# A change to a kernel

A Trainium2 kernel in raw Bass. Each change is traced through the code before it is run; then its result is given, and at the end why.

## The inputs

From the reference program:

~~~python
D_MODEL = 1024
BATCH = 1
SEQ = 512
DEPTH = 1
DEC_BATCH = 8
DEC_SEQ = 1
PAST_LEN = 1024
PAGE_SIZE = 128
LRU_WIDTH = D_MODEL // 2
LRU_BLOCKS = 8
LRU_BLOCK = LRU_WIDTH // LRU_BLOCKS
CONV_WIDTH = 4
LRU_C = 8.0
N_HEADS = 8
N_KV_HEADS = 2
HEAD_DIM = 64
Q_PER_KV = N_HEADS // N_KV_HEADS
ATTN_WIDTH = N_HEADS * HEAD_DIM
KV_WIDTH = N_KV_HEADS * HEAD_DIM
WINDOW = 128
BLOCK = 128
MIX_WIDTH = LRU_WIDTH + ATTN_WIDTH
IN_WIDTH = 2 * LRU_WIDTH + ATTN_WIDTH + 2 * KV_WIDTH
SPLITS = (LRU_WIDTH, 2 * LRU_WIDTH, 2 * LRU_WIDTH + ATTN_WIDTH, 2 * LRU_WIDTH + ATTN_WIDTH + KV_WIDTH)
N_GROUPS = 4
EXPERTS_PER_GROUP = 8
N_EXPERTS = N_GROUPS * EXPERTS_PER_GROUP
TOP_K = 2
D_EXPERT = D_MODEL // 4
DEEPNORM_ALPHA = (2.0 * DEPTH) ** 0.25
DEEPNORM_BETA = (8.0 * DEPTH) ** -0.25
LN_EPS = 1e-5
RMS_EPS = 1e-6
kernel_name = 'hymba_rglru_swa_sink_hier_moe_deepnorm_step'
~~~

The reference program's inputs, by name, type and shape:

~~~text
x_prompt: float32 [1, 512, 1024]
x_sample: float32 [8, 1, 1024]
c_prompt: float32 [1, 1024]
c_sample: float32 [8, 1024]
state_conv: float32 [1, 8, 3, 512]
state_h: float32 [1, 8, 512]
cache_k: float32 [1, 8, 128, 2, 64]
cache_v: float32 [1, 8, 128, 2, 64]
w_ada: float32 [1, 1024, 6144]
b_ada: float32 [1, 6144]
w_in: float32 [1, 1024, 1792]
conv_w: float32 [1, 4, 512]
conv_b: float32 [1, 512]
w_rg_a: float32 [1, 8, 64, 64]
b_rg_a: float32 [1, 8, 64]
w_rg_x: float32 [1, 8, 64, 64]
b_rg_x: float32 [1, 8, 64]
lru_lambda: float32 [1, 512]
sinks: float32 [1, 8]
g_lru: float32 [1, 512]
g_attn: float32 [1, 512]
w_out: float32 [1, 1024, 1024]
ln1_g: float32 [1, 1024]
ln1_b: float32 [1, 1024]
w_group: float32 [1, 1024, 4]
b_group: float32 [1, 4]
w_router: float32 [1, 4, 1024, 8]
b_router: float32 [1, 4, 8]
w_gate: float32 [1, 32, 1024, 256]
w_up: float32 [1, 32, 1024, 256]
w_down: float32 [1, 32, 256, 1024]
ln2_g: float32 [1, 1024]
ln2_b: float32 [1, 1024]
~~~

## The kernel

This version passes the check below. Parts that the changes do not touch are left out, as marked.

~~~python
import concourse.bass as bass
from concourse import mybir
from contextlib import ExitStack
F32 = mybir.dt.float32
BF16 = mybir.dt.bfloat16
I32 = mybir.dt.int32
U32 = mybir.dt.uint32
ALU = mybir.AluOpType
ACT = mybir.ActivationFunctionType
AX = mybir.AxisListType
P = 128
D = 1024
KD = D // P
T = 512
NS = 8
NT = T + NS
TT = T // P
HALF = 256
NC = NS + 1
# ... lines 20 to 27 left out
NG, EPG, NE = 4, 8, 32
DE = 256
NA, NB = EPG, (NE - EPG) // 2
NU = NA + NB
# ... lines 32 to 39 stand in the diff
LATER = LATER_A + LATER_B
ALPHA = 2.0 ** 0.25
LN_EPS = 1e-5
# ... lines 43 to 45 left out
NOWHERE = 1 << 20
# ... lines 47 to 50 left out
def build(nc, A, O):
    ctx = ExitStack()
    with ctx:
        base = (nc.sbuf_base + 63) // 64 * 64
# ... lines 55 to 62 left out
        def row(name, shape, region, off, dt=F32):
            return place(name, shape, at[region] + off, dt)
# ... lines 65 to 74 left out
        def late(name, shape, dt=F32):
            n = 4
            for d in shape[1:]:
                n *= d
            t = row(name, shape, "w", late_at[0], dt)
            late_at[0] += (n + 31) // 32 * 32
            assert late_at[0] <= size["w"]
            return t
        x_tok = row("x_tok", [P, TT + 1, D], "x", 0)
# ... lines 84 to 96 left out
        X = [row("X0", [P, D], "y", 0), row("X1", [P, D], "m", 16384)]
        ln2b = row("ln2b", [P, D], "y", 12288)
        XT = row("XT", [P, KD, P], "y", 8192)
        silu_g = row("silu_g", [P, DE], "w", 24576)
        z = row("z", [P, DE], "w", 25600)
        zT = row("zT", [P, 2, P], "w", 26624)
        yo = row("yo", [P, D], "y", 4096)
# ... lines 104 to 114 left out
        mod = row("mod", [P, 5, D], "m", 0)
        sq = row("sq", [P, FW, NT], "h", 0)
        smod = row("smod", [NS, 4, D], "h", 0)
# ... lines 118 to 142 left out
        rs = row("rs", [P, 264], "r", 96448)
        gb = row("gb", [P, D], "r", 67584)
        EXW = 2 * KD * DE + 2 * D
# ... lines 146 to 154 stand in the diff
        ones_bf = small("ones_bf", [P, P], BF16)
        ones = small("ones", [P, 32])
# ... lines 157 to 180 left out
        st2 = small("st2", [P, TT + 1, 4])
        eps2 = small("eps2", [P, 1])
        hot = small("hot", [P, TT + 1, NE], BF16)
        wt = small("wt", [P, TT + 1, 2])
# ... lines 185 to 190 left out
        uend = late("uend", [P, NU])
        uend_i = late("uend_i", [P, NU], I32)
# ... lines 193 to 195 left out
        sgrid = row("sgrid", [P, NSTEP], "y", 4608)
# ... lines 197 to 211 left out
        place_i = late("place_i", [P, 2, NSTEP], I32)
        arm_i = late("arm_i", [P, NSTEP], I32)
        before = late("before", [P, LATER_A, LATER_B])
# ... lines 215 to 226 stand in the diff
        step_hot = row("step_hot", [P, (TT + 1) * 2, NSTEP], "w", 13312)
        empty = row("empty", [P, NSTEP], "w", 15360)
        later_half = row("later_half", [P, NSTEP], "w", 15616)
# ... lines 230 to 242 stand in the diff
        y_dram = nc.dram_tensor("y_dram", (2 * NT, D), F32).ap()
        def sem(name):
            return ctx.enter_context(nc.semaphore(name))
        c_in, x_in, small_in, kv_in, brow_in, wrg_in = (sem(n) for n in ("c_in", "x_in", "small_in", "kv_in", "brow_in", "wrg_in"))
        ada_in = [sem(f"ada_in{i}") for i in range(4)]
        ada2_in = [sem(f"ada2_in{i}") for i in range(4)]
        win_in = [sem(f"win_in{i}") for i in range(3)]
        wout_in, mod_in, smod_in, lnp_in, wr_in = (sem(n) for n in ("wout_in", "mod_in", "smod_in", "lnp_in", "wr_in"))
        wA_in, wB_in = [sem(f"wA_in{i}") for i in range(ABUF)], [sem(f"wB_in{i}") for i in range(BBUF)]
        dA_in, dB_in = [sem(f"dA_in{i}") for i in range(ABUF)], [sem(f"dB_in{i}") for i in range(BBUF)]
        consts, kz_zero = sem("consts"), sem("kz_zero")
        csil_ready, cT_ps, cT_ready = sem("csil_ready"), sem("cT_ps"), sem("cT_ready")
        xT_ps, xT_v, xT_a, xs_ps = sem("xT_ps"), sem("xT_v"), sem("xT_a"), sem("xs_ps")
        small_ps, small_ready = sem("small_ps"), sem("small_ready")
        ada_used, m_ready, m_stored = sem("ada_used"), sem("m_ready"), sem("m_stored")
        mT_ps, mT_ready = sem("mT_ps"), sem("mT_ready")
# ... lines 259 to 273 left out
        yg_ready, L_ps, A_ps, L_ready, A_used = (sem(n) for n in (
            "yg_ready", "L_ps", "A_ps", "L_ready", "A_used"))
        var_ready, std_ready, norm_ready, xhat_ready, x1_ready, h2_ready = (sem(n) for n in (
            "var_ready", "std_ready", "norm_ready", "xhat_ready", "x1_ready", "h2_ready"))
        h2_stored, x1_stored = [sem("h2_stored0"), sem("h2_stored1")], sem("x1_stored")
        h2T_ps, h2T_v, h2T_a, lgT_ps, lgT_ready, lg_ps = (sem(n) for n in (
            "h2T_ps", "h2T_v", "h2T_a", "lgT_ps", "lgT_ready", "lg_ps"))
        top_ready, top_exp, hot_ready, rank_ps, rows_ready, slot_ready = (sem(n) for n in (
            "top_ready", "top_exp", "hot_ready", "rank_ps", "rows_ready", "slot_ready"))
        place_ps, idx_made, count_ps, steps_ready = (sem(n) for n in (
            "place_ps", "idx_made", "count_ps", "steps_ready"))
        idx_ready = sem("idx_ready")
        X_in = [sem(f"X_in{j}") for j in range(2)]
        XT_ps, XT_v, XT_a, gu_ps, silu_done, z_ready, zT_ps, zT_ready, y_ps, y_v, y_a = (sem(n) for n in (
# ... lines 288 to 299 stand in the diff
        MIX = [(i, t, P if t < TT else NS) for i, t in enumerate([*range(TT - 1), TT, TT - 1])]
        block = ctx.enter_context(nc.Block())
# ... lines 302 to 307 left out
        def _(sp):
            sp.dma_start(crow[0:NS, :], A["c_sample"][:, :]).then_inc(c_in, 16)
            sp.dma_start(crow[NS:NC, :], A["c_prompt"][:, :]).then_inc(c_in, 16)
            wa = A["w_ada"][0].rearrange("(p k) n -> p k n", k=KD)
            for j in range(KD):
                if j == 2:
                    sp.dma_start(x_tok[:, 0:TT, :], A["x_prompt"][0].rearrange("(t p) d -> p t d", p=P)).then_inc(x_in, 16)
# ... lines 315 to 359 left out
            for n, i in enumerate((2, 4, 3)):
                sp.dma_start(mod[:, n, :], m_dram[NS:NC, i, :].broadcast_to((P, D))).then_inc(mod_in, 16)
            sp.dma_start(mod[:, 3, :], A["ln1_g"].broadcast_to((P, D))).then_inc(mod_in, 16)
            sp.dma_start(mod[:, 4, :], A["ln1_b"].broadcast_to((P, D))).then_inc(mod_in, 16)
# ... lines 364 to 368 left out
            for n, i in enumerate((2, 4, 3)):
                sp.dma_start(smod[:, n, :], m_dram[0:NS, i, :]).then_inc(smod_in, 16)
            sp.wait_ge(O_stored, 2 * TT)
            sp.dma_start(wr[:, :, 0:NG], pair_rows(A["w_group"][0])).then_inc(wr_in, 16)
# ... lines 373 to 383 stand in the diff
            load_b(1, 0)
            sp.wait_ge(lg_ps, 1)
            sp.wait_ge(h2_stored[0], 16 * (TT // 2 + 1))
            sp.wait_ge(h2_stored[1], 16 * (TT // 2))
            load_b(1, 1)
# ... lines 389 to 394 stand in the diff
                    sp.dma_start(to[:, 0:KD * DE], g).then_inc(got, 16)
                    sp.dma_start(to[:, KD * DE:GU], u_).then_inc(got, 16)
# ... lines 397 to 403 left out
            for n in range(LATER):
# ... lines 405 to 416 left out
                for a in range(ABUF):
                    with sp.If(place == a):
                        sp.wait_ge(y_ps, free)
                        later_expert(e, wA[a], (False, True), dA_in[a])
                for b in range(BBUF):
                    with sp.If(place == ABUF + b):
# ... lines 423 to 445 stand in the diff
            def link(ins):
                steps[0] += 1
                ins.then_inc(pool_step, 1)
                pool.wait_ge(pool_step, steps[0])
            def step(ins):
                steps[0] += 1
                ins.then_inc(pool_step, 1)
# ... lines 453 to 466 left out
            pool.affine_select(out=ident[:, :], in_=ident[:, :], compare_op=ALU.not_equal, fill=1.0, base=0,
                               pattern=[[-1, P]], channel_multiplier=1).then_inc(consts, 1)
            step(pool.affine_select(out=mask[:, 0, :], in_=mask[:, 0, :], compare_op=ALU.is_ge, fill=NEG, base=0,
                                    pattern=[[1, P]], channel_multiplier=-1))
            step(pool.affine_select(out=mask[:, 1, :], in_=mask[:, 1, :], compare_op=ALU.is_ge, fill=NEG, base=0,
                                    pattern=[[-1, P]], channel_multiplier=1))
            step(pool.affine_select(out=tri[:, :], in_=tri[:, :], compare_op=ALU.is_gt, fill=0.0, base=0,
                                    pattern=[[1, P]], channel_multiplier=-1))
# ... lines 475 to 501 left out
            def late_bias_and_states():
# ... lines 503 to 508 left out
                rows_ = tails[:, :, :].rearrange("r f p -> r (f p)")
# ... lines 510 to 516 left out
                for n in range(2):
                    pool.dma_start(O[8 + n][0, :, WIN - 1].rearrange("b k d -> b (k d)"), knv[:, n, :]).then_inc(state_done, 16)
# ... lines 519 to 527 left out
            for rows_, n, got in ((mod, P, None), (smod, NS, smod_in)):
                if got is not None:
                    pool.wait_ge(got, 48)
                link(pool.tensor_tensor(gb[0:n, :], rows_[0:n, 1, :], mod[0:n, 4, :], ALU.mult))
                link(pool.tensor_tensor(rows_[0:n, 2, :], rows_[0:n, 2, :], gb[0:n, :], ALU.add))
# ... lines 533 to 539 stand in the diff
            link(pool.tensor_copy(sgrid[:, :], sgrid_i[:, :]))
            link(pool.iota(lanes_i[:, :], pattern=[[1, P]], base=0, channel_multiplier=0))
            link(pool.tensor_copy(lanes_f[:, :], lanes_i[:, :]))
# ... lines 543 to 548 stand in the diff
                pool.wait_ge(consts, 3)
                return values if len(values) > 1 else values[0]
            def first_gather(s):
                pool.indirect_dma_start(X[s][:, :], None, h_dram[:, :], bass.IndirectOffsetOnAxis(ap=idx_all[:, 0, s:s + 1], axis=0),
                                        bounds_check=NT - 1, oob_is_err=False).then_inc(X_in[s], 16)
            def gather(s, j, n):
                pool.tensor_copy(gidx[:, j:j + 1], idx_all[:, 0, bass.ds(s, 1)]).then_inc(idx_ready, 1)
                pool.wait_ge(idx_ready, counted(n + 1))
# ... lines 557 to 569 stand in the diff
                scatter(s)
            first_gather(0)
            first_gather(1)
            with pool.Fori(0, MINSTEP // 4) as i:
                for j in range(4):
# ... lines 575 to 586 stand in the diff
            pool.tensor_tensor(mark[:, :], mark[:, :], mark[:, :], ALU.add).then_inc(experts_done, 1)
        @block.scalar
        def _(act):
            steps = [0]
            def link(ins):
                steps[0] += 1
                ins.then_inc(act_step, 1)
                act.wait_ge(act_step, steps[0])
            act.wait_ge(c_in, 32)
            act.activation(csil[:, :], crow[:, :], ACT.Silu).then_inc(csil_ready, 1)
            act.dma_start(prm[0:16, :], A["conv_w"][0].rearrange("k (f p) -> (k f) p", p=P)).then_inc(small_in, 16)
# ... lines 598 to 723 left out
            def xhat(i, t, n):
# ... lines 725 to 727 left out
                act.activation(x_tok[0:n, t, :], u[0:n, i % 2, :], ACT.Identity, scale=st1[0:n, 2:3],
                               bias=st1[0:n, 3:4]).then_inc(xhat_ready, 1)
            def copy_h2T(i, t, n):
                act.wait_ge(h2T_ps, 2 * i + 2)
                act.activation(h2T[:, 4:8, t * P:t * P + n], B[5][:, :].rearrange("p (k m) -> p k m", m=P)[:, :, 0:n], ACT.Copy).then_inc(h2T_a, 1)
# ... lines 733 to 740 left out
            act.wait_ge(top_ready, 1)
            act.activation(gt[:, 1, :, :], gt[:, 0, :, :], ACT.Exp).then_inc(top_exp, 1)
# ... lines 743 to 752 stand in the diff
                act.activation(zT[:, :, :], B[4][:, 0:2 * P].rearrange("p (k m) -> p k m", m=P), ACT.Copy).then_inc(zT_ready, 1)
# ... lines 754 to 780 stand in the diff
            def link(ins):
                steps[0] += 1
                ins.then_inc(dve_step, 1)
                dve.wait_ge(dve_step, steps[0])
            def step(ins):
                steps[0] += 1
                ins.then_inc(dve_step, 1)
            def settle():
                dve.wait_ge(dve_step, steps[0])
            dve.wait_ge(cT_ps, 1)
            dve.wait_ge(consts, 3)
            dve.tensor_copy(cT[:, :, 0:NC], B[7][:, 0:KD * 16].rearrange("p (k c) -> p k c", c=16)[:, :, 0:NC]).then_inc(cT_ready, 1)
            for k in range(0, KD, 2):
                dve.wait_ge(xT_ps, k + 1)
                dve.tensor_copy(hT[:, k, 0:T], B[k % 4][:, :]).then_inc(xT_v, 1)
# ... lines 796 to 1126 left out
            link(dve.tensor_copy(rank_i[:, 0, :, :], rank[:, :, :]))
            step(dve.tensor_tensor(rank_i[:, 1, :, :], rank_i[:, 0, :, :], shift_i[:, :, :], ALU.arith_shift_right))
            link(dve.scalar_tensor_tensor(out=base_of[:, :, :], in0=rank[:, :, :], scalar=float(LANE), in1=base_of[:, :, :],
# ... lines 1130 to 1136 stand in the diff
                return v.rearrange("p t (c a) -> p (t c) a", a=1).broadcast_to((P, (TT + 1) * 2, n))
            step(dve.tensor_tensor(step_hot[:, :, :], sgrid[:, :].rearrange("p (a s) -> p a s", a=1).broadcast_to((P, (TT + 1) * 2, NSTEP)),
                                   pairs(step_i[:, :, :], NSTEP), ALU.is_equal))
# ... lines 1140 to 1142 left out
            dve.tensor_tensor(step_hot[:, :, :], step_hot[:, :, :], pairs(pair_id[:, :, :], NSTEP), ALU.mult).then_inc(slot_ready, 1)
# ... lines 1144 to 1148 left out
            dve.wait_ge(place_ps, 1)
            step(dve.tensor_scalar(empty[:, :], B[3][:, 0:NSTEP], 0.5, float(NOWHERE), ALU.is_lt, ALU.mult))
            step(dve.tensor_scalar(later_half[:, :], B[3][:, 0:NSTEP], NT + 0.5, float(-NT), ALU.is_gt, ALU.mult))
# ... lines 1152 to 1157 stand in the diff
                                   start_a.rearrange("p (i j) -> p i j", j=1).broadcast_to((P, LATER_A, LATER_B)), ALU.is_lt))
            step(dve.tensor_reduce(loads[:, 0, 0:LATER_A], before[:, :, :], AX.X, ALU.add))
            link(dve.tensor_reduce(loads[:, 0, LATER_A:LATER], before[:, :, :].rearrange("p i j -> p j i"), AX.X, ALU.add))
# ... lines 1161 to 1183 left out
            link(dve.tensor_scalar(place_i[:, :, :], unit_i[:, :, :], 1, None, ALU.bitwise_and))
            step(dve.scalar_tensor_tensor(out=arm_i[:, :], in0=place_i[:, 0, :], scalar=float(BBUF), in1=place_i[:, 1, :],
# ... lines 1186 to 1199 stand in the diff
            def copy_XT(n):
# ... lines 1201 to 1254 stand in the diff
            pe.wait_ge(csil_ready, 1)
            for k in range(KD):
                last = pe.transpose(B[7][:, 16 * k:16 * k + NC], csil[:, k::KD], ident[0:NC, 0:NC])
            last.then_inc(cT_ps, 1)
            def modulation(chunks):
                for j in chunks:
# ... lines 1261 to 1267 left out
                    else:
                        pe.wait_ge(ada_in[j] if j < 4 else yy_in[j - 4], 16)
# ... lines 1270 to 1534 left out
            pe.wait_ge(slot_ready, 1)
            for t, n in TILES:
                for c in range(2):
# ... lines 1538 to 1543 stand in the diff
                last.then_inc(XT_ps, 1)
            def lanes(a, b):
                return [wA[a], wA[a], wB[b][:, 0, :], wB[b][:, 1, :]]
            def one(n):
                arm = pe.value_load(arm_i[0:1, bass.ds(n, 1)], min_val=0, max_val=ABUF * BBUF - 1)
                need_a = pe.value_load(wneed[0:1, 0, bass.ds(n, 1)], min_val=32, max_val=16 * NA + 16)
                need_b = pe.value_load(wneed[0:1, 1, bass.ds(n, 1)], min_val=64, max_val=32 * NB)
                for a in range(ABUF):
                    for b in range(BBUF):
                        with pe.If(arm == BBUF * a + b):
                            pe.wait_ge(XT_v, n + 1)
                            pe.wait_ge(XT_a, n + 1)
                            pe.wait_ge(wA_in[a], need_a)
                            pe.wait_ge(wB_in[b], need_b)
                            for k in range(KD):
                                for g, w in enumerate(lanes(a, b)):
                                    gu = w[:, 0:GU].rearrange("p (c k f) -> p c k f", c=2, k=KD)
                                    last = pe.matmul(B[2][32 * g:32 * g + 32, :], XT[:, k, 32 * g:32 * g + 32],
                                                     gu[:, :, k, :], start=(k == 0), stop=(k == KD - 1))
                            last.then_inc(gu_ps, 1)
                parity = pe.value_load(odd[0:1, :, :].rearrange("p a b -> p (a b)")[:, bass.ds(n, 1)], min_val=0, max_val=1)
                for p in range(2):
                    with pe.If(parity == 1 - p):
                        pe.wait_ge(X_in[p], 8 * n + (24 if p == 0 else 16))
                        transpose_X(p, 0)
                        pe.wait_ge(z_ready, n + 1)
                        for k in range(2):
                            last = pe.transpose(B[4][:, k * P:(k + 1) * P], z[:, k::2], ident[:, :])
                        last.then_inc(zT_ps, 1)
                        transpose_X(p, 1)
                for a in range(ABUF):
# ... lines 1575 to 1582 stand in the diff
                                for c in range(2):
                                    dn = GU + k * D + c * 512
                                    for g, w in enumerate(lanes(a, b)):
                                        last = pe.matmul(B[5 + c][32 * g:32 * g + 32, :], zT[:, k, 32 * g:32 * g + 32],
                                                         w[:, dn:dn + 512], start=(k == 0), stop=(k == 1))
                            last.then_inc(y_ps, 1)
            pe.wait_ge(steps_ready, 1)
            pe.wait_ge(X_in[0], 16)
# ... lines 1591 to 1611 stand in the diff
        "ln2_g", "ln2_b"]
_OUTS = [(1, T, D), (NS, 1, D), (1, 1, CW - 1, W), (1, 1, W), (1, 1, WIN, NKV, HD), (1, 1, WIN, NKV, HD),
         (1, NS, CW - 1, W), (1, NS, W), (1, NS, WIN, NKV, HD), (1, NS, WIN, NKV, HD)]
def kernel(**inputs):
# ... lines 1616 to 1619 left out
    arrays, A, O = {}, {}, []
    for name in _INS:
        a = np.ascontiguousarray(inputs[name])
        arrays[f"in_{name}"] = a
        A[name] = nc.dram_tensor(f"in_{name}", a.shape, mybir.dt.from_np(a.dtype), kind="ExternalInput").ap()
    for i, shape in enumerate(_OUTS):
        O.append(nc.dram_tensor(f"out_{i}", shape, F32, kind="ExternalOutput").ap())
# ... lines 1627 to 1629 left out
~~~

## The check

Each version is built for the chip and then run in the instruction-level simulator with its race detector on. The run must end, and the outputs must be finite and agree with the reference within bounds. A version can fail by a data race, a semaphore race, a deadlock, NaN or inf, wrong values, a read of memory that it has not written, or a refusal by the build. The simulator fills memory that was never written with NaN and refuses most reads of bytes that still belong to an earlier tile.

## Change 1, to the kernel above

~~~diff
--- before.py
+++ after.py
@@ -32,8 +32,10 @@
 WA, WB = 64, 32
 MAXSTEP = max((2 * NT + (WA - 1) * NA) // WA, (2 * NT + (WB - 1) * NB) // WB)
 MINSTEP = max(NA, NB)
-NSTEP = MAXSTEP + 2
+NSTEP = (MAXSTEP + 2 + 15) // 16 * 16
 LANE = 64
+SD = NS * D // P
+PS = P // NS
 assert NSTEP <= LANE
 ABUF, BBUF = 2, 2
 LATER_A, LATER_B = NA - ABUF, NB - BBUF
@@ -146,9 +148,28 @@
         GU = 2 * KD * DE
         wA = [row("wA0", [P, EXW], "r", 0), row("wA1", [P, EXW], "r", 4 * EXW)]
         wB = [row("wB0", [P, 2, EXW], "x", 0), row("wB1", [P, 2, EXW], "r", 8 * EXW)]
-        yy = row("yy", [P, TT + 1, 2, D], "r", 0)
-        wdiag = row("wdiag", [P, TT + 1, 2, P], "r", 65536)
-        yout = row("yout", [P, 2, D], "w", 0)
+        yy = [row(f"yy{t}", [P, 2, D], "r", 8192 * t) for t in range(TT - 1)] + [row(f"yy{TT - 1}", [P, 2, D], "h", 0)]
+        yout = row("yout", [P, TT, D], "r", 24576)
+        spare = row("spare", [P, D], "r", 40960)
+        scaled_ = row("scaled_", [P, 2, D], "r", 49152)
+        gate_row = row("gate_row", [P, D], "w", 0)
+        ysam = row("ysam", [P, D], "w", 4096)
+        wl = row("wl", [P, NSTEP], "w", 16896)
+        tok_hot = row("tok_hot", [P, T], "w", 17408)
+        per_row = row("per_row", [P, P], "w", 19456)
+        aident = row("aident", [P, P], "w", 19968)
+        sam = row("sam", [P, 4, SD], "w", 20480)
+        ys = row("ys", [P, 2, SD], "w", 21504)
+        sf = row("sf", [P, 2, SD], "w", 22016)
+        ssum = row("ssum", [P, 8], "w", 22528)
+        w_now = row("w_now", [P, 1], "w", 22560)
+        last_step_f = row("last_step_f", [P, 1], "w", 22592)
+        tok_last = row("tok_last", [P, TT], "w", 22624)
+        of_last = row("of_last", [P, NSTEP], "w", 22656)
+        is_last = row("is_last", [P, NSTEP], "w", 22848)
+        no_sample = row("no_sample", [P, NSTEP], "w", 23040)
+        earlier_i = row("earlier_i", [P, 1], "w", 23424, I32)
+        no_prompt = row("no_prompt", [P, NSTEP], "w", 23232)
         ident = small("ident", [P, P])
         mask = small("mask", [P, 2, P])
         tri = small("tri", [P, P], BF16)
@@ -215,12 +236,12 @@
         turn_of = late("turn_of", [P, LATER])
         loads = late("loads", [P, 2, LATER])
         loads_i = late("loads_i", [P, 4, LATER], I32)
-        sorted_ = row("sorted_", [P, LATER, LATER], "y", 8800)
+        sorted_ = row("sorted_", [P, LATER, LATER], "y", 8960)
         wneed = late("wneed", [P, 2, NSTEP], I32)
         steps_i = late("steps_i", [P, 1], I32)
         steps_f = late("steps_f", [P, 1])
         ends_i = late("ends_i", [P, 2, 3], I32)
-        idx_all = late("idx_all", [P, 2, NSTEP], I32)
+        idx_all = late("idx_all", [P, 3, NSTEP], I32)
         lane_i = late("lane_i", [P, TT + 1, 2], I32)
         step_i = late("step_i", [P, TT + 1, 2], I32)
         lane_hot = row("lane_hot", [P, (TT + 1) * 2, P], "w", 8192)
@@ -230,13 +251,14 @@
         lanes_i = row("lanes_i", [P, P], "w", 15872, I32)
         lanes_f = row("lanes_f", [P, P], "w", 16384)
         gidx = late("gidx", [P, 2], I32)
-        sidx = late("sidx", [P, 1], I32)
+        sidx = late("sidx", [P, 2], I32)
         mark = small("mark", [P, 1])
         code_a = small("code_a", [P, (LATER_A + ABUF - 1) // ABUF * ABUF], I32)
         odd = small("odd", [P, (NSTEP + 1) // 2, 2], I32)
         code_b = small("code_b", [P, LATER_B], I32)
         code = small("code", [P, LATER])
-        B = [ctx.enter_context(nc.psum_tensor(f"B{i}", [P, 512], F32)) for i in range(8)]
+        PB = [ctx.enter_context(nc.psum_tensor(f"PB{i}", [P, 2, 512], F32)) for i in range(4)]
+        B = [PB[i // 2][:, i % 2, :] for i in range(8)]
         m_dram = nc.dram_tensor("m_dram", (NC, 6, D), F32).ap()
         h_dram = nc.dram_tensor("h_dram", (NT, D), F32).ap()
         x1_dram = nc.dram_tensor("x1_dram", (NT, D), F32).ap()
@@ -288,12 +310,13 @@
             "XT_ps", "XT_v", "XT_a", "gu_ps", "silu_done", "z_ready", "zT_ps", "zT_ready", "y_ps", "y_v", "y_a"))
         y_out = sem("y_out")
         experts_done, yy_in, out_ready, out_done = sem("experts_done"), [sem(f"yy_in{i}") for i in range(TT + 1)], sem("out_ready"), [sem("out_done0"), sem("out_done1")]
-        wdiag_ready, ysum_ps, gated = (sem(n) for n in ("wdiag_ready", "ysum_ps", "gated"))
+        ysum_ps = sem("ysum_ps")
         state_done, cache_done = sem("state_done"), sem("cache_done")
         dve_step, act_step, pool_step = sem("dve_step"), sem("act_step"), sem("pool_step")
         ORDER = [0, 8, 1, 9, 2, 10, 3, 11, 12, 13, 4, 5, 6, 7]
         WCH = [0, 4, 1, 5, 6, 2, 3]
         GELU_AT, K_AT = 10, 8
+        PAIR = [1, 0, 2, 3]
         LAST = [max(q for q in range(len(ORDER)) if ORDER[q] // 2 == c) for c in WCH]
         HALVES = [(0, HALF), (HALF, NT - HALF)]
         TILES = [(t, P) for t in range(TT)] + [(TT, NS)]
@@ -373,11 +396,19 @@
             for g in range(NG):
                 sp.dma_start(wr[:, :, NG + g * EPG:NG + (g + 1) * EPG], pair_rows(A["w_router"][0, g])).then_inc(wr_in, 16)
             for i, t, n in MIX:
+                if i == TT:
+                    sp.wait_ge(rows_ready, 3)
+                    for c in range(2):
+                        for b in range(TT):
+                            sp.dma_start(y_dram[c * NT + b * P:c * NT + (b + 1) * P, :], X[0][:, :]).then_inc(x1_stored, 16)
                 sp.wait_ge(h2_ready, i + 1)
                 sp.dma_start(h_dram[t * P:t * P + n, :], h2[0:n, i % 2, :]).then_inc(h2_stored[i % 2], 16)
                 sp.wait_ge(x1_ready, i + 1)
                 sp.dma_start(x1_dram[t * P:t * P + n, :], x_tok[0:n, t, :]).then_inc(x1_stored, 16)
-            sp.wait_ge(x1_stored, 16 * (TT + 1))
+            sp.wait_ge(L_ps, TT + 1)
+            sp.wait_ge(A_ps, TT)
+            sp.dma_start(gate_row[:, :], m_dram[NS:NC, 5, :].broadcast_to((P, D))).then_inc(smod_in, 16)
+            sp.wait_ge(x1_stored, 16 * (3 * TT + 1))
             load_b(0, 0)
             load_b(0, 1)
             sp.wait_ge(lgT_ps, 2)
@@ -389,6 +420,12 @@
             sp.wait_ge(steps_ready, 1)
             sp.dma_start(mod[:, 3, :], A["ln2_g"].broadcast_to((P, D))).then_inc(lnp_in, 16)
             sp.dma_start(ln2b[:, :], A["ln2_b"].broadcast_to((P, D))).then_inc(lnp_in, 16)
+            sp.dma_start(sam[:, 0, :], x1_dram[T:NT, :].rearrange("r (q d) -> (r q) d", d=SD)).then_inc(lnp_in, 16)
+            for r in range(NS):
+                sp.dma_start(sam[PS * r:PS * (r + 1), 1, :], m_dram[r, 5, :].rearrange("(q d) -> q d", d=SD)).then_inc(lnp_in, 16)
+            for n, a in ((2, "ln2_g"), (3, "ln2_b")):
+                for r in range(NS):
+                    sp.dma_start(sam[PS * r:PS * (r + 1), n, :], A[a][0].rearrange("(q d) -> q d", d=SD)).then_inc(lnp_in, 16)
             def later_expert(e, to, parts, got):
                 g, u_, d = (w[bass.ds(e, 1)].rearrange("a p k f -> p (a k f)") for w in (wg_d, wu_d, wd_d))
                 if parts[0]:
@@ -423,23 +460,25 @@
                         sp.wait_ge(y_ps, free)
                         for q in range(2):
                             later_expert(e + q, wB[b][:, q, :], (False, True), dB_in[b])
-            last_step = sp.value_load(uend_i[0:1, NU - 2:NU - 1], min_val=1, max_val=MAXSTEP)
-            sp.wait_ge(y_ps, last_step)
-            sp.dma_start(mod[:, 0, :], m_dram[NS:NC, 5, :].broadcast_to((P, D))).then_inc(lnp_in, 16)
-            sp.dma_start(smod[:, 3, :], m_dram[0:NS, 5, :]).then_inc(lnp_in, 16)
-            sp.dma_start(x_tok[:, 0:TT, :], x1_dram[0:T, :].rearrange("(t p) d -> p t d", p=P)).then_inc(lnp_in, 16)
-            sp.dma_start(x_tok[0:NS, TT, :], x1_dram[T:NT, :]).then_inc(lnp_in, 16)
+            earlier_out = sp.value_load(earlier_i[0:1, 0:1], min_val=32 * (MINSTEP - 1), max_val=32 * MAXSTEP)
+            ends_a, ends_b = [sp.value_load(uend_i[0:1, unit:unit + 1], min_val=1, max_val=MAXSTEP) for unit in (NA - 2, NU - 2)]
+            sp.wait_ge(y_ps, ends_a)
+            sp.wait_ge(y_ps, ends_b)
+            sp.dma_start(x_tok[:, 0:TT, :], x1_dram[0:T, :].rearrange("(t p) d -> p t d", p=P)).then_inc(yy_in[TT], 16)
+            sp.wait_ge(y_out, earlier_out)
+            for t in range(TT):
+                sp.dma_start(yy[t][:, :, :], y_dram.rearrange("(c n) d -> n c d", c=2)[t * P:(t + 1) * P, :, :]).then_inc(yy_in[t], 16)
             sp.wait_ge(experts_done, 1)
-            for t, n in TILES:
-                for c in range(2):
-                    sp.dma_start(yy[0:n, t, c, :], y_dram[c * NT + t * P:c * NT + t * P + n, :]).then_inc(yy_in[t], 16)
+            for c in range(2):
+                sp.dma_start(ys[:, c, :], y_dram[c * NT + T:c * NT + NT, :].rearrange("r (q d) -> (r q) d", d=SD)).then_inc(lnp_in, 16)
             yp = O[0][0].rearrange("(t p) d -> t p d", p=P)
-            for t, n in TILES:
+            for t in range(TT):
                 sp.wait_ge(out_ready, t + 1)
-                dst = yp[t] if t < TT else O[1].rearrange("b s d -> (b s) d")
-                sp.dma_start(dst, yout[0:n, t % 2, :]).then_inc(out_done[t % 2], 16)
-            sp.wait_ge(out_done[0], 16 * (TT // 2 + 1))
-            sp.wait_ge(out_done[1], 16 * (TT // 2))
+                sp.dma_start(yp[t], yout[:, t, :]).then_inc(out_done[0], 16)
+            sp.wait_ge(out_ready, TT + 1)
+            sp.dma_start(O[1].rearrange("b s (q d) -> (b s q) d", d=SD), sf[:, 0, :]).then_inc(out_done[1], 16)
+            sp.wait_ge(out_done[0], 16 * TT)
+            sp.wait_ge(out_done[1], 16)
         @block.gpsimd
         def _(pool):
             steps = [0]
@@ -533,7 +572,12 @@
                 pool.tensor_tensor(rows_[0:n, 1, :], rows_[0:n, 1, :], mod[0:n, 3, :], ALU.mult).then_inc(rows_ready, 1)
             pool.wait_ge(L_ps, TT + 1)
             pool.wait_ge(A_ps, TT)
-            step(pool.memset(X[0][:, :], 0.0))
+            pool.memset(X[0][:, :], 0.0).then_inc(rows_ready, 1)
+            link(pool.memset(per_row[:, :], 1.0 / D))
+            link(pool.affine_select(out=per_row[:, :], in_=per_row[:, :], compare_op=ALU.is_ge, fill=0.0, base=0,
+                                    pattern=[[-PS, NS], [0, PS]], channel_multiplier=1))
+            link(pool.affine_select(out=per_row[:, :], in_=per_row[:, :], compare_op=ALU.is_ge, fill=0.0, base=PS - 1,
+                                    pattern=[[PS, NS], [0, PS]], channel_multiplier=-1))
             pool.wait_ge(x1_ready, TT + 1)
             step(pool.memset(X[1][:, :], 0.0))
             link(pool.iota(sgrid_i[:, :], pattern=[[1, NSTEP]], base=0, channel_multiplier=0))
@@ -543,6 +587,7 @@
             pool.memset(mark[:, :], 0.0).then_inc(rows_ready, 1)
             pool.wait_ge(h2_stored[0], 16 * (TT // 2 + 1))
             pool.wait_ge(h2_stored[1], 16 * (TT // 2))
+            pool.wait_ge(x1_stored, 16 * (3 * TT + 1))
             pool.wait_ge(idx_made, 1)
             def counted(*values):
                 values = [v if isinstance(v, int) else pool.to_reg(v) for v in values]
@@ -557,13 +602,14 @@
                 pool.indirect_dma_start(X[j][:, :], None, h_dram[:, :], bass.IndirectOffsetOnAxis(ap=gidx[:, j:j + 1], axis=0),
                                         bounds_check=NT - 1, oob_is_err=False).then_inc(X_in[j], 16)
             def scatter(s):
-                outputs = counted(s + 2)
+                outputs = counted(2 * s + 3)
                 pool.wait_ge(y_v, outputs)
                 pool.wait_ge(y_a, outputs)
-                pool.tensor_copy(sidx[:, :], idx_all[:, 1, bass.ds(s, 1)]).then_inc(idx_ready, 1)
+                pool.tensor_copy(sidx[:, :], idx_all[:, 1:3, bass.ds(s, 1)].rearrange("p c s -> p (c s)")).then_inc(idx_ready, 1)
                 pool.wait_ge(idx_ready, counted(2 * s + 2))
-                pool.indirect_dma_start(y_dram[:, :], bass.IndirectOffsetOnAxis(ap=sidx[:, :], axis=0),
-                                        yo[:, :], None, bounds_check=2 * NT - 1, oob_is_err=False).then_inc(y_out, 16)
+                for c, rows_ in enumerate((yo, ysam)):
+                    pool.indirect_dma_start(y_dram[:, :], bass.IndirectOffsetOnAxis(ap=sidx[:, c:c + 1], axis=0),
+                                            rows_[:, :], None, bounds_check=2 * NT - 1, oob_is_err=False).then_inc(y_out, 16)
             def one(s, j):
                 pool.wait_ge(XT_ps, counted(2 * s + 2))
                 gather(s + 2, j, 2 * s)
@@ -575,12 +621,17 @@
                     one(4 * i + j, j % 2)
             pool.wait_ge(steps_ready, 1)
             nsteps = pool.value_load(steps_i[0:1, 0:1], min_val=MINSTEP, max_val=MAXSTEP)
-            with pool.Fori(MINSTEP // 4, MAXSTEP // 4) as i:
+            def quad(i):
                 with pool.If(nsteps > 4 * i):
                     for j in range(4):
                         with pool.If(nsteps > 4 * i + j):
                             one(4 * i + j, j % 2)
-            ends = [pool.value_load(ends_i[0:1, 0, j:j + 1], min_val=16, max_val=16 * (MAXSTEP + 1)) for j in range(3)]
+            with pool.Fori(MINSTEP // 4, MINSTEP // 4 + 1) as i:
+                quad(i)
+            with pool.If(nsteps > MINSTEP + 4):
+                with pool.Fori(MINSTEP // 4 + 1, MAXSTEP // 4) as i:
+                    quad(i)
+            ends = [pool.value_load(ends_i[0:1, 0, j:j + 1], min_val=16, max_val=32 * (MAXSTEP + 1)) for j in range(3)]
             pool.wait_ge(y_out, ends[0])
             pool.wait_ge(X_in[0], ends[1])
             pool.wait_ge(X_in[1], ends[2])
@@ -743,10 +794,12 @@
             act.wait_ge(top_ready, 2)
             act.activation(col[:, 5, :], col[:, 4, :], ACT.Exp).then_inc(top_exp, 1)
             act.activation(st1[:, 1:2], st1[:, 0:1], ACT.Copy).then_inc(y_a, 1)
+            act.wait_ge(idx_made, 2)
             def copy_XT(n):
                 act.wait_ge(XT_ps, 2 * n + 2)
                 act.activation(XT[:, 4:8, :], B[1][:, :].rearrange("p (k m) -> p k m", m=P), ACT.Copy).then_inc(XT_a, 1)
             def one(n, first):
+                act.activation(w_now[:, :], wl[:, bass.ds(n, 1)], ACT.Copy).then_inc(silu_done, 1)
                 act.wait_ge(gu_ps, n + 1)
                 act.activation(silu_g[:, :], B[2][:, 0:DE], ACT.Silu).then_inc(silu_done, 1)
                 act.wait_ge(zT_ps, n + 1)
@@ -754,27 +807,36 @@
                 copy_XT(n + 1)
                 act.wait_ge(y_ps, n + 1)
                 if not first:
-                    act.wait_ge(y_out, 16 * n)
-                act.activation(yo[:, 512:D], B[6][:, :], ACT.Copy).then_inc(y_a, 1)
+                    act.wait_ge(y_out, 32 * n)
+                act.activation(ysam[:, 512:D], B[6][:, :], ACT.Copy).then_inc(y_a, 1)
+                act.wait_ge(y_v, 2 * n + 2)
+                act.activation(ysam[:, 0:512], B[5][:, :], ACT.Copy).then_inc(y_a, 1)
             copy_XT(0)
             one(0, True)
             with act.Fori(1, MINSTEP) as n:
                 one(n, False)
             nsteps = act.value_load(steps_i[0:1, 0:1], min_val=MINSTEP, max_val=MAXSTEP)
-            with act.Fori(MINSTEP // 4, MAXSTEP // 4) as i:
+            def quad(i):
                 with act.If(nsteps > 4 * i):
                     for j in range(4):
                         with act.If(nsteps > 4 * i + j):
                             one(4 * i + j, False)
-            def row_stats(t, n):
-                f, spare = yy[0:n, t, 0, :], yy[0:n, t, 1, :]
-                act.wait_ge(var_ready, TT + 2 + t)
-                link(act.activation(spare, f, ACT.Copy, accum_out=st2[0:n, t, 0:1]))
-                link(act.activation(st2[0:n, t, 1:2], st2[0:n, t, 0:1], ACT.Copy, scale=-1.0 / D))
-                link(act.activation(spare, f, ACT.Square, bias=st2[0:n, t, 1:2], accum_out=st2[0:n, t, 0:1]))
-                act.activation(st2[0:n, t, 2:3], st2[0:n, t, 0:1], ACT.Sqrt, scale=1.0 / D, bias=eps2[0:n, :]).then_inc(std_ready, 1)
-            for t, n in TILES:
-                row_stats(t, n)
+            with act.Fori(MINSTEP // 4, MINSTEP // 4 + 1) as i:
+                quad(i)
+            with act.If(nsteps > MINSTEP + 4):
+                with act.Fori(MINSTEP // 4 + 1, MAXSTEP // 4) as i:
+                    quad(i)
+            act.wait_ge(steps_ready, 1)
+            link(act.activation(ssum[:, 7:8], eps2[:, :], ACT.Sqrt))
+            for t in range(TT):
+                act.wait_ge(ysum_ps, t + 1)
+                total = PB[PAIR[t]][:, :, :].rearrange("p c d -> p (c d)")
+                link(act.activation(spare[:, :], total, ACT.Copy, accum_out=st2[:, t, 0:1]))
+                link(act.activation(st2[:, t, 1:2], st2[:, t, 0:1], ACT.Copy, scale=-1.0 / D))
+                link(act.activation(spare[:, :], total, ACT.Square, bias=st2[:, t, 1:2], accum_out=st2[:, t, 0:1]))
+                act.activation(st2[:, t, 2:3], st2[:, t, 0:1], ACT.Sqrt, scale=1.0 / D, bias=eps2[:, :]).then_inc(std_ready, 1)
+            act.wait_ge(ysum_ps, TT + 2)
+            act.activation(ssum[:, 3:4], B[2][:, 8:9], ACT.Sqrt, bias=eps2[:, :]).then_inc(std_ready, 1)
         @block.vector
         def _(dve):
             steps = [0]
@@ -1130,7 +1192,7 @@
                                           op0=ALU.mult, op1=ALU.add))
             link(dve.tensor_tensor(wide[:, :, :], rank_i[:, 1, :, :], wide[:, :, :], ALU.mult))
             link(dve.tensor_tensor(slot[:, :, :], wide[:, :, :], base_of[:, :, :], ALU.add))
-            dve.wait_ge(rows_ready, 3)
+            dve.wait_ge(rows_ready, 4)
             step(dve.tensor_scalar(lane_i[:, :, :], slot[:, :, :], 6, None, ALU.arith_shift_right))
             link(dve.tensor_scalar(step_i[:, :, :], slot[:, :, :], LANE - 1, None, ALU.bitwise_and))
             def pairs(v, n):
@@ -1152,6 +1214,31 @@
             settle()
             link(dve.scalar_tensor_tensor(out=idx_all[:, 1, :], in0=B[3][:, 0:NSTEP], scalar=1.0, in1=empty[:, :], op0=ALU.subtract, op1=ALU.add))
             dve.tensor_tensor(idx_all[:, 0, :], idx_all[:, 1, :], later_half[:, :], ALU.add).then_inc(idx_made, 1)
+            step(dve.tensor_tensor(step_hot[:, :, :], sgrid[:, :].rearrange("p (a s) -> p a s", a=1).broadcast_to((P, (TT + 1) * 2, NSTEP)),
+                                   pairs(step_i[:, :, :], NSTEP), ALU.is_equal))
+            settle()
+            dve.tensor_tensor(step_hot[:, :, :], step_hot[:, :, :], pairs(wt[:, :, :], NSTEP), ALU.mult).then_inc(slot_ready, 1)
+            link(dve.tensor_tensor(steps_f[:, :], uend[:, NA - 1:NA], uend[:, NU - 1:NU], ALU.max))
+            link(dve.tensor_scalar(last_step_f[:, :], steps_f[:, :], -1.0, None, ALU.add))
+            step(dve.tensor_scalar(earlier_i[:, :], last_step_f[:, :], 32.0, None, ALU.mult))
+            step(dve.tensor_scalar(is_last[:, :], sgrid[:, :], last_step_f[:, 0:1], float(NOWHERE), ALU.is_equal, ALU.mult))
+            step(dve.scalar_tensor_tensor(out=of_last[:, :], in0=sgrid[:, :], scalar=last_step_f[:, 0:1], in1=idx_all[:, 0, :],
+                                          op0=ALU.is_equal, op1=ALU.mult))
+            step(dve.tensor_scalar(no_sample[:, :], idx_all[:, 0, :], T - 0.5, float(NOWHERE), ALU.is_gt, ALU.mult))
+            step(dve.tensor_scalar(no_prompt[:, :], idx_all[:, 0, :], T - 0.5, float(NOWHERE), ALU.is_lt, ALU.mult))
+            settle()
+            step(dve.tensor_tensor(idx_all[:, 2, :], idx_all[:, 1, :], no_prompt[:, :], ALU.add))
+            link(dve.tensor_tensor(no_sample[:, :], no_sample[:, :], is_last[:, :], ALU.add))
+            step(dve.tensor_tensor(idx_all[:, 1, :], idx_all[:, 1, :], no_sample[:, :], ALU.add))
+            link(dve.tensor_reduce(tok_last[:, 0:1], of_last[:, :], AX.X, ALU.add))
+            for b in range(1, TT):
+                step(dve.tensor_scalar(tok_last[:, b:b + 1], tok_last[:, 0:1], float(-b * P), None, ALU.add))
+            settle()
+            for b in range(TT):
+                step(dve.tensor_scalar(tok_hot[:, b * P:(b + 1) * P], lanes_f[:, :], tok_last[:, b:b + 1], None, ALU.is_equal))
+            step(dve.tensor_scalar(aident[:, :], ident[:, :], ALPHA, None, ALU.mult))
+            dve.wait_ge(place_ps, 2)
+            dve.tensor_copy(wl[:, :], B[3][:, 64:64 + NSTEP]).then_inc(idx_made, 1)
             step(dve.tensor_copy(uend_i[:, :], uend[:, :]))
             start_a, start_b = uend[:, ABUF - 1:NA - 1], uend[:, NA + BBUF - 1:NU - 1]
             link(dve.tensor_tensor(before[:, :, :], start_b.rearrange("p (i j) -> p i j", i=1).broadcast_to((P, LATER_A, LATER_B)),
@@ -1186,14 +1273,15 @@
                                           op0=ALU.mult, op1=ALU.add))
             step(dve.tensor_scalar(wneed[:, 0, :], round_i[:, 0, :], 32.0, 32.0, ALU.mult, ALU.add))
             step(dve.tensor_scalar(wneed[:, 1, :], round_i[:, 1, :], 64.0, 64.0, ALU.mult, ALU.add))
-            link(dve.tensor_tensor(steps_f[:, :], uend[:, NA - 1:NA], uend[:, NU - 1:NU], ALU.max))
             step(dve.tensor_copy(steps_i[:, :], steps_f[:, :]))
-            step(dve.tensor_scalar(ends_i[:, 1, 0:1], steps_f[:, :], 2.0, None, ALU.mult))
+            step(dve.tensor_scalar(ends_i[:, 1, 0:1], steps_f[:, :], 4.0, None, ALU.mult))
             step(dve.tensor_scalar(ends_i[:, 1, 1:2], steps_f[:, :], 3.0, None, ALU.add))
             link(dve.tensor_scalar(ends_i[:, 1, 2:3], steps_f[:, :], 2.0, None, ALU.add))
             link(dve.tensor_scalar(ends_i[:, 1, :], ends_i[:, 1, :], 1, None, ALU.arith_shift_right))
             step(dve.tensor_scalar(ends_i[:, 0, :], ends_i[:, 1, :], 16.0, None, ALU.mult))
             step(dve.memset(mark[:, :], 0.0))
+            step(dve.memset(eps2[:, :], LN_EPS))
+            settle()
             dve.memset(st1[:, 2:3], 0.0).then_inc(steps_ready, 1)
             dve.memset(st1[:, 3:4], 0.0).then_inc(y_v, 1)
             dve.wait_ge(steps_ready, 1)
@@ -1201,54 +1289,68 @@
                 dve.wait_ge(XT_ps, 2 * n + 1)
                 dve.tensor_copy(XT[:, 0:4, :], B[0][:, :].rearrange("p (k m) -> p k m", m=P)).then_inc(XT_v, 1)
             def one(n, first):
-                dve.wait_ge(silu_done, n + 1)
                 if not first:
                     dve.wait_ge(zT_ps, n)
-                dve.tensor_tensor(z[:, :], silu_g[:, :], B[2][:, DE:2 * DE], ALU.mult).then_inc(z_ready, 1)
+                dve.wait_ge(silu_done, 2 * n + 2)
+                dve.scalar_tensor_tensor(out=z[:, :], in0=silu_g[:, :], scalar=w_now[:, 0:1], in1=B[2][:, DE:2 * DE],
+                                         op0=ALU.mult, op1=ALU.mult).then_inc(z_ready, 1)
                 copy_XT(n + 1)
                 dve.wait_ge(y_ps, n + 1)
                 if not first:
-                    dve.wait_ge(y_out, 16 * n)
-                dve.tensor_copy(yo[:, 0:512], B[5][:, :]).then_inc(y_v, 1)
+                    dve.wait_ge(y_out, 32 * n)
+                dve.tensor_tensor(yo[:, 0:512], B[5][:, :], gate_row[:, 0:512], ALU.mult).then_inc(y_v, 1)
+                dve.wait_ge(y_a, 2 * n + 2)
+                dve.tensor_tensor(yo[:, 512:D], B[6][:, :], gate_row[:, 512:D], ALU.mult).then_inc(y_v, 1)
+            dve.wait_ge(smod_in, 64)
             copy_XT(0)
             one(0, True)
             with dve.Fori(1, MINSTEP) as n:
                 one(n, False)
             nsteps = dve.value_load(steps_i[0:1, 0:1], min_val=MINSTEP, max_val=MAXSTEP)
-            with dve.Fori(MINSTEP // 4, MAXSTEP // 4) as i:
+            def quad(i):
                 with dve.If(nsteps > 4 * i):
                     for j in range(4):
                         with dve.If(nsteps > 4 * i + j):
                             one(4 * i + j, False)
-            for t, n in TILES:
-                for c in range(2):
-                    dve.tensor_scalar(wdiag[0:n, t, c, 0:n], ident[0:n, 0:n], wt[0:n, t, c:c + 1], None, ALU.mult).then_inc(wdiag_ready, 1)
-            step(dve.memset(eps2[:, :], LN_EPS))
-            dve.wait_ge(lnp_in, 96)
-            def gated_sum(t, n):
-                f = yy[0:n, t, 0, :]
-                for c in range(2):
-                    dve.wait_ge(ysum_ps, 2 * t + c + 1)
-                    gate = mod[:, 0, c * 512:(c + 1) * 512] if t < TT else smod[0:NS, 3, c * 512:(c + 1) * 512]
-                    dve.tensor_tensor(f[:, c * 512:(c + 1) * 512], B[2 * (t % 2) + c][0:n, :], gate, ALU.mult).then_inc(gated, 1)
-                dve.wait_ge(gated, 2 * (t + 1))
-                settle()
-                dve.scalar_tensor_tensor(out=f, in0=x_tok[0:n, t, :], scalar=ALPHA, in1=f, op0=ALU.mult, op1=ALU.add).then_inc(var_ready, 1)
-            def scaled(t, n):
-                f = yy[0:n, t, 0, :]
+            with dve.Fori(MINSTEP // 4, MINSTEP // 4 + 1) as i:
+                quad(i)
+            with dve.If(nsteps > MINSTEP + 4):
+                with dve.Fori(MINSTEP // 4 + 1, MAXSTEP // 4) as i:
+                    quad(i)
+            dve.wait_ge(lnp_in, 16 * (3 + 3 * NS))
+            def normalised(t):
+                total = PB[PAIR[t]][:, :, :].rearrange("p c d -> p (c d)")
+                f = scaled_[:, t % 2, :]
                 dve.wait_ge(std_ready, TT + 2 + t)
-                link(dve.reciprocal(st2[0:n, t, 3:4], st2[0:n, t, 2:3]))
-                link(dve.scalar_tensor_tensor(out=f, in0=f, scalar=st2[0:n, t, 1:2], in1=mod[0:n, 3, :],
-                                              op0=ALU.add, op1=ALU.mult))
-                if t >= 2:
-                    dve.wait_ge(out_done[t % 2], 16 * (t // 2))
-                dve.scalar_tensor_tensor(out=yout[0:n, t % 2, :], in0=f, scalar=st2[0:n, t, 3:4], in1=ln2b[0:n, :],
+                link(dve.reciprocal(st2[:, t, 3:4], st2[:, t, 2:3]))
+                link(dve.scalar_tensor_tensor(out=f, in0=total, scalar=st2[:, t, 1:2], in1=mod[:, 3, :], op0=ALU.add, op1=ALU.mult))
+                dve.scalar_tensor_tensor(out=yout[:, t, :], in0=f, scalar=st2[:, t, 3:4], in1=ln2b[:, :],
                                          op0=ALU.mult, op1=ALU.add).then_inc(out_ready, 1)
-            for t, n in TILES:
-                gated_sum(t, n)
-                if t:
-                    scaled(*TILES[t - 1])
-            scaled(*TILES[TT])
+            def sample_sum():
+                dve.wait_ge(lnp_in, 16 * (5 + 3 * NS))
+                link(dve.tensor_tensor(sf[:, 0, :], ys[:, 0, :], ys[:, 1, :], ALU.add))
+                link(dve.tensor_tensor(sf[:, 0, :], sf[:, 0, :], sam[:, 1, :], ALU.mult))
+                link(dve.scalar_tensor_tensor(out=sf[:, 0, :], in0=sam[:, 0, :], scalar=ALPHA, in1=sf[:, 0, :], op0=ALU.mult, op1=ALU.add))
+                dve.tensor_reduce(ssum[:, 0:1], sf[:, 0, :], AX.X, ALU.add).then_inc(var_ready, 1)
+            def sample_squares():
+                dve.wait_ge(ysum_ps, TT + 1)
+                link(dve.tensor_copy(ssum[:, 1:2], B[2][:, 0:1]))
+                link(dve.tensor_scalar(sf[:, 0, :], sf[:, 0, :], ssum[:, 1:2], None, ALU.subtract))
+                link(dve.tensor_tensor(sf[:, 1, :], sf[:, 0, :], sf[:, 0, :], ALU.mult))
+                dve.tensor_reduce(ssum[:, 2:3], sf[:, 1, :], AX.X, ALU.add).then_inc(var_ready, 1)
+            def sample_normalised():
+                dve.wait_ge(std_ready, TT + 2 + TT)
+                link(dve.reciprocal(ssum[:, 4:5], ssum[:, 3:4]))
+                link(dve.scalar_tensor_tensor(out=sf[:, 0, :], in0=sf[:, 0, :], scalar=ssum[:, 4:5], in1=sam[:, 2, :],
+                                              op0=ALU.mult, op1=ALU.mult))
+                dve.tensor_tensor(sf[:, 0, :], sf[:, 0, :], sam[:, 3, :], ALU.add).then_inc(out_ready, 1)
+            normalised(0)
+            normalised(1)
+            sample_sum()
+            normalised(2)
+            sample_squares()
+            normalised(3)
+            sample_normalised()
         @block.tensor
         def _(pe):
             pe.wait_ge(consts, 2)
@@ -1538,6 +1640,12 @@
                     last = pe.matmul(B[3][:, 0:NSTEP], lane_hot[0:n, 2 * t + c, :], step_hot[0:n, 2 * t + c, :],
                                      start=(t + c == 0), stop=(t + c == TT + 1))
             last.then_inc(place_ps, 1)
+            pe.wait_ge(slot_ready, 2)
+            for t, n in TILES:
+                for c in range(2):
+                    last = pe.matmul(B[3][:, 64:64 + NSTEP], lane_hot[0:n, 2 * t + c, :], step_hot[0:n, 2 * t + c, :],
+                                     start=(t + c == 0), stop=(t + c == TT + 1))
+            last.then_inc(place_ps, 1)
             def transpose_X(p, half):
                 for k in range(4 * half, 4 * half + 4):
                     last = pe.transpose(B[half][:, (k % 4) * P:(k % 4 + 1) * P], X[p][:, k::KD], ident[:, :])
@@ -1575,8 +1683,8 @@
                     for b in range(BBUF):
                         with pe.If(arm == BBUF * a + b):
                             pe.wait_ge(zT_ready, n + 1)
-                            pe.wait_ge(y_v, n + 1)
-                            pe.wait_ge(y_a, n + 1)
+                            pe.wait_ge(y_v, 2 * n + 1)
+                            pe.wait_ge(y_a, 2 * n + 1)
                             pe.wait_ge(dA_in[a], need_a)
                             pe.wait_ge(dB_in[b], need_b)
                             for k in range(2):
@@ -1591,21 +1699,37 @@
             transpose_X(0, 0)
             transpose_X(0, 1)
             nsteps = pe.value_load(steps_i[0:1, 0:1], min_val=MINSTEP, max_val=MAXSTEP)
-            with pe.Fori(0, MAXSTEP // 4) as i:
-                with pe.If(nsteps > 4 * i):
-                    with pe.Fori(0, 4) as j:
-                        with pe.If(nsteps > 4 * i + j):
-                            one(4 * i + j)
-            pe.wait_ge(wdiag_ready, 2 * (TT + 1))
-            for t, n in TILES:
-                pe.wait_ge(yy_in[t], 48 if t < 4 else 32)
-                if t >= 2:
-                    pe.wait_ge(gated, 2 * (t - 1))
+            with pe.Fori(0, (MAXSTEP + 15) // 16) as o:
+                with pe.If(nsteps > 16 * o):
+                    with pe.Fori(0, 4) as i:
+                        with pe.If(nsteps > 16 * o + 4 * i):
+                            with pe.Fori(0, 4) as j:
+                                with pe.If(nsteps > 16 * o + 4 * i + j):
+                                    one(16 * o + 4 * i + j)
+            def add_up(t):
+                bank = PB[PAIR[t]]
+                pe.wait_ge(yy_in[t], 32)
                 for c in range(2):
+                    half = slice(c * 512, (c + 1) * 512)
+                    pe.matmul(bank[:, c, :], aident[:, :], x_tok[:, t, half], start=True, stop=False)
                     for e in range(2):
-                        last = pe.matmul(B[2 * (t % 2) + c][0:n, :], wdiag[0:n, t, e, 0:n], yy[0:n, t, e, c * 512:(c + 1) * 512],
-                                         start=(e == 0), stop=(e == 1))
-                    last.then_inc(ysum_ps, 1)
+                        pe.matmul(bank[:, c, :], ident[:, :], yy[t][:, e, half], start=False, stop=False)
+            def add_last(t):
+                for c in range(2):
+                    last = pe.matmul(PB[PAIR[t]][:, c, :], tok_hot[:, t * P:(t + 1) * P], yo[:, c * 512:(c + 1) * 512], start=False, stop=True)
+                last.then_inc(ysum_ps, 1)
+            pe.wait_ge(yy_in[TT], 16)
+            add_up(0)
+            pe.wait_ge(y_v, 2 * nsteps + 1)
+            pe.wait_ge(y_a, 2 * nsteps + 1)
+            add_last(0)
+            for t in range(1, TT):
+                add_up(t)
+                add_last(t)
+            pe.wait_ge(out_ready, 1)
+            for j in range(2):
+                pe.wait_ge(var_ready, TT + 2 + j)
+                pe.matmul(B[2][:, 8 * j:8 * j + 1], per_row[:, :], ssum[:, 2 * j:2 * j + 1], start=True, stop=True).then_inc(ysum_ps, 1)
 _INS = ["x_prompt", "x_sample", "c_prompt", "c_sample", "state_conv", "state_h", "cache_k", "cache_v", "w_ada", "b_ada",
         "w_in", "conv_w", "conv_b", "w_rg_a", "b_rg_a", "w_rg_x", "b_rg_x", "lru_lambda", "sinks", "g_lru", "g_attn",
         "w_out", "ln1_g", "ln1_b", "w_group", "b_group", "w_router", "b_router", "w_gate", "w_up", "w_down",
~~~

### Trace

1. The diff, hunk by hunk.
 - Constants: `NSTEP` 46 to 48, plus `SD = 64` and `PS = 16`.
 - Layout: `yy` becomes four tiles in "r" and "h"; `yout`, `spare`, `scaled_` go in "r"; `gate_row`, `ysam` and small tiles go in "w". `sorted_` moves, `idx_all` has 3 rows, `sidx` 2 columns.
 - PSUM: four two-bank `PB` tiles with `B` as views.
 - Semaphores: `wdiag_ready` and `gated` go.
 - SP: zero fill of `y_dram` on `x1_stored`, `gate_row` on `smod_in`, 25 more loads on `lnp_in`, early `x_tok` and `yy` loads, `ys` on `lnp_in`, new output stores.
 - Pool: third `rows_ready`, `per_row`, two scatters per step, split loops.
 - ACT: `w_now`, `ysam`, statistics from PSUM.
 - DVE: index rows, `wl`, gated `yo`, new tail.
 - PE: weight matmul in B[3], a nested loop, sums in PSUM.

2. Sizes. `MAXSTEP = max(1544//64, 1412//32) = 44` and `MINSTEP = 12`. PE's nested loop could index up to 47, and `NSTEP = 48` covers it. In "w": `step_hot` 13312+1920 = 15232, below 15360; `lanes_f` ends at 16896 where `wl` starts; `tok_hot` ends at 19456, `aident` at 20480, `sam` at 21504, `sf` at 22528, `no_prompt` at 23424, `earlier_i` at 23428, below `silu_g` at 24576. `gate_row` and `ysam` fill 0..8192, below `lane_hot`. No overlap among printed tiles. The start of the late area is left out.

3. Can early `yy` loads overwrite live weights? `4*EXW = 24576`, so `yy0..2` cover exactly `wA0`. Its last A unit is 6, and SP waits `y_ps` for `uend[NA - 2]`. `wB0` is last used by B unit 10, `uend[NU - 2]`, and `x_tok` lies there. The bounds `16 * NA + 16` and `32 * NB` on `wneed` only admit units up to 7 and 11, both place 1, after a side runs out. `yout`, `spare` and `scaled_` lie in `wA1` and `wB1` and are written only after `ysum_ps`, behind every expert matmul. Closed.

4. Zero fill. `rows_ready`: two row products, then `X[0]` memset = 3, then `mark` = 4. SP waits 3 and DVE 4. `x1_stored` takes 5 + 8 = 13 DMAs, 208 = `16 * (3 * TT + 1)`. Pool waits 208 before `first_gather(0)` overwrites `X[0]` and before any scatter. Closed. For `smod_in`, pool's wait for 48 precedes its `rows_ready` 3, which SP needs before issuing the fourth load. That partial wait has one set of increments.

5. Step handshakes. `y_v` and `y_a` start at 1. Step 0 makes 2 and 3; step 5 makes 12 and 13; step 43 ends at 89. PE's `2 * n + 1`, the pool's `2 * s + 3` and the exchange on `2 * n + 2` agree. DVE takes B[5] while ACT takes B[6], then they swap after the other's increment, so no bank collision. `w_now` for step n+1 follows ACT's wait for `zT_ps` n+1, which follows `z_ready`; it is not overwritten early.

6. Can `y_out >= earlier_out` be met by the last scatter? `earlier_i` is 32*(nsteps-1). Scatter s waits for `y_v` 2s+3, and DVE gave that only after `y_out >= 32*s`. So the last scatter starts after all earlier ones landed. It writes only sample rows, since `is_last` pushes prompt rows out of bounds, while `yy` reads rows 0..511 and 520..1031. The bytes are disjoint.

7. Index arithmetic. `idx_all[:, 2]` is formed from row 1 before row 1 receives `no_sample`. The write of `idx_all[:, 0]` counts on `idx_made`, but later DVE steps are waited for before `of_last` reads it; the DVE queue is FIFO. `tok_hot` picks out last-step tokens and `yo` is already weighted and gated. Empty lanes hold about 2^20 and match nothing. `wl` shares bank B[3], but `slot_ready` 2 follows DVE's reads there. Values agree.

8. Tail. `yy_in[0..3]` carry an earlier 16, as `yy_in[j - 4]` in the modulation shows, so 32 is right; `yy_in[TT]` gets 16. t = 0 sums in banks 2,3, free since `z_ready` and the weight copy; t = 1..3 follow `y_v`, `y_a` at `2 * nsteps + 1`. `ysum_ps` reaches 6. `std_ready` and `var_ready` carry 5 from the first norm, so `TT + 2 + t` fits. B[2] is reused after `out_ready` 1. No cycle is seen.

9. `lnp_in`. Loads: 2 + 1 + 8 + 16 = 27, so `dve.wait_ge(lnp_in, 16 * (3 + 3 * NS))` waits for 432. The two `ys` loads raise the same semaphore to 464, awaited in `sample_sum`. Are the `ys` increments ordered after DVE's wait for 432? SP issues them after `experts_done`, which follows the pool's waits on `y_out`, `X_in[0]` and `X_in[1]`. DVE has given its last `y_v` by then, but its `lnp_in` wait comes after that increment and signals nobody until `out_ready`, which SP awaits only later.

10. Does anything force the first 27 to land before `ys` is issued? SP never waits on `lnp_in`, and neither PE nor the pool does. The Trainium skill's DMA page says completion is not FIFO per issuing engine, and warns that two DMAs in flight on one semaphore can satisfy a threshold with the later one's increments. So, if nothing else orders them, 432 can be met by part of the 27 plus `ys` increments, leaving `mod[:, 3]`, `ln2b` or `sam` unlanded. In practice the 27 start many steps earlier, so values would come out right. The old code waited once, for the full 96.

11. Remaining places. `pattern=[[-PS, NS], [0, PS]]` over a flat 128 column tile has the right element count; what the builder requires there is not shown. `sidx` merges a strided pair with a size-1 dimension, also plausible. The two-bank ACT reads are allowed by the Trainium skill's advanced details page, and DVE's combined operation has only one PSUM tensor input.

12. The forecast is a semaphore race on `lnp_in`: the partial wait for 432 shares its counter with later loads that no wait on `lnp_in` orders behind it. A checker that only follows observed timing could miss such a gap. The disjoint last scatter would be a data race only to a checker blind to row indices, so it ranks below.

Verdict before the run: it fails with a semaphore race (chance of passing: 40 in 100).

### Result

The version passed the check. It also gave the right result on a Trainium2 chip.

## Why change 1 passed

A near version failed with a data race:

~~~text
RaceCondition: Single-core race (core 0)
READ(yy0_119) without proper synchronization with prior op WRITE(yy0_119) that updates yy_in0 to 32, but this READ only waited on yy_in0 >= 16. The prior op is SDMA packets on HWDGE queue of SP (qSPDynamicHW) engines 0,1,2,3,4,5,6,7,8,9,10,11,12,13,14,15 (#195 on engine 0).
Prior Instruction I-2679 :  SP DMACopy wait:S[y_out]>=R[SP_tmp_2676] out=[dt.float32@yy0_119_set:[[2048, 128], [1024, 2], [1, 1024]]] in=[dt.float32@y_dram_set:[[1024, 128], [532480, 2], [1, 1024]]] queue=qSPDynamicHW mode=Copy oob_is_err=True cce_op=AluOpType.bypass single_packet=False ant_dge_precooked=True  update:S[yy_in0]+=16
[cut]
~~~

From that version to this one (the hunks that bear on the fault; 3 others are left out):

~~~diff
--- before.py
+++ after.py
@@ -1707,5 +1709,5 @@
             def add_up(t):
                 bank = PB[PAIR[t]]
-                pe.wait_ge(yy_in[t], 16)
+                pe.wait_ge(yy_in[t], 32)
                 for c in range(2):
                     half = slice(c * 512, (c + 1) * 512)
~~~

The near version broke at PE's first read of a `yy` tile. `yy_in[0]` to `yy_in[3]` are not fresh counters: the modulation code waits `pe.wait_ge(ada_in[j] if j < 4 else yy_in[j - 4], 16)`, so each already holds 16 from an earlier load. The new single load of `yy[t]` raises it to 32, and `pe.wait_ge(yy_in[t], 32)` is met only after that load.

The near version had `pe.wait_ge(yy_in[t], 16)`. Its message names the pair: the SP DMACopy writing `yy0_119` "updates yy_in0 to 32", while the read "only waited on yy_in0 >= 16". The old kernel's `48 if t < 4 else 32` was protected the same way: 16 old plus two loads.

The deciding rule comes from the message: where a read is ordered only by a wait on the semaphore that the producing DMA raises, the waited value must reach the count that DMA sets. The DMA page agrees that only the full count means the data has landed.

The early load itself is safe. It follows `32*(nsteps-1)` on `y_out`, and the last scatter writes only sample rows, 512 to 519 and 1032 to 1039, which no `yy` load reads.

On `lnp_in`, the first 27 loads reach 432 and the two `ys` loads reach 464; DVE waits for both values.

The trace in hindsight. The steps that went wrong are step 10, on the missing order, and step 12, the forecast; step 9 is right about the counts. Step 10 saw that no wait on `lnp_in` orders the `ys` loads behind the first 27, and step 12 forecast that the check would fail on it. It granted that a checker following observed timing could miss such a gap, yet ranked a rejection as the likelier result.

The printed code issues the 27 right after `sp.wait_ge(steps_ready, 1)`, but `ys` only after `sp.wait_ge(experts_done, 1)`, behind at least 12 expert steps. Step 10 itself noted the early start, but not these later expert loads.

The simulator reported nothing on `lnp_in`, and the chip gave the right result in its run.

Step 8 had already closed the real risk correctly: `yy_in` carries 16, so 32 is right. The counts in the other steps hold on recounting.

To carry over. When a change reduces the loads on a reused semaphore, add the count left by its earlier use and check that each wait equals the value the new load reaches. For a shared counter with loads issued far apart, before calling an order missing, look for waits on loads issued in between on the same queue and the same engines.
